# A change to a kernel

A Trainium2 kernel in raw Bass. Each change is traced through the code before it is run; then its result is given, and at the end why.

## The inputs

From the reference program:

~~~python
D_MODEL = 1024
BATCH = 1
SEQ = 256
DEPTH = 2
CHUNK = 64
Q_BLOCK = 128
NORM_EPS = 1e-6
NEG_INF = -1e30
N_EVEN = (DEPTH + 1) // 2
N_ODD = DEPTH // 2
RWKV_HEAD_DIM = 64
RWKV_WIDTH = D_MODEL // 2
RWKV_HEADS = RWKV_WIDTH // RWKV_HEAD_DIM
DECAY_LORA = 64
ICLR_LORA = 64
GATE_LORA = 160
RWKV_GN_EPS = 1e-5 * RWKV_HEAD_DIM
RWKV_SPLITS = (RWKV_WIDTH, 2 * RWKV_WIDTH, 3 * RWKV_WIDTH,
               3 * RWKV_WIDTH + DECAY_LORA, 3 * RWKV_WIDTH + DECAY_LORA + ICLR_LORA)
RWKV_COLS = 3 * RWKV_WIDTH + DECAY_LORA + ICLR_LORA + GATE_LORA
S5_WIDTH = D_MODEL - RWKV_WIDTH
S5_GROUP = 16
S5_GROUPS = S5_WIDTH // S5_GROUP
S5_STATE = 64
S5_DT_MIN = 1e-3
S5_DT_MAX = 1e-1
IN_COLS = RWKV_COLS + S5_WIDTH
MIX_WIDTH = RWKV_WIDTH + S5_WIDTH
DIFF_HEAD_DIM = 64
DIFF_V_DIM = 2 * DIFF_HEAD_DIM
DIFF_HEADS = D_MODEL // DIFF_V_DIM
DIFF_WIDTH = DIFF_HEADS * DIFF_V_DIM
MEM_LEN = 256
MEM_HEADS = 4
MEM_HEAD_DIM = D_MODEL // MEM_HEADS
D_FF = 2816
N_EXPERTS = 8
TOP_K = 2
def setup_inputs(seed=0):
    out = dict(first_inputs(seed))
    for name, value in second_inputs(seed + 1).items():
        if name != "x":
            out[name + "_2"] = value
    return out
def setup_inputs(seed=0):
    import zlib
    import numpy as np
    out = dict(_drawn_inputs(seed))
    spreads = {}
    factors = {'norm_xattn': 4.277,
     'norm_mem': 3.4,
     'xa_q_gain': 3.645,
     'xa_k_gain': 3.684,
     'rw_k_k': 7.463,
     's5_lam_re': 200.0,
     's5_b_glu': 2.719,
     'da_lam_q1': 25.817,
     'q_norm_2': 3.664,
     'conv_b_2': 5.832,
     'da_q_gain': 4.366,
     'da_k_gain': 4.727,
     'da_lam_k2': 4.632,
     'da_sub_gain': 4.121,
     'moe_b_router': 16.68}
    for name, (base, spread) in spreads.items():
        noise = np.random.default_rng([zlib.crc32(name.encode()), seed]).standard_normal(out[name].shape)
        drawn = base * np.exp(spread * noise) if base else spread * noise
        out[name] = jnp.asarray(drawn.astype(out[name].dtype))
    for name, factor in factors.items():
        out[name] = (out[name] * factor).astype(out[name].dtype)
    return out
~~~

## The kernel

This version passes the check below. Parts that the changes do not touch are left out, as marked.

~~~python
from contextlib import ExitStack
import numpy as np
import concourse.bass as bass
from concourse import mybir
F32 = mybir.dt.float32
F32R = mybir.dt.float32r
ALU = mybir.AluOpType
ACT = mybir.ActivationFunctionType
AX_X = mybir.AxisListType.X
P = 128
T = 256
TT = T // P
D = 1024
# ... lines 14 to 17 left out
CHUNK = 2048
D_FF = 2816
FT = D_FF // P
N_EXPERTS = 8
# ... lines 22 to 52 left out
    rows = [strict, upto, folded, -upto]
    half = np.arange(64)
# ... lines 55 to 58 left out
    rows.append(np.tile(np.eye(64, dtype=f), (2, 1)))
    c["chunk_masks"] = np.concatenate(rows, 1)
    half = 16
# ... lines 62 to 80 left out
        self.sem, self.base, self.total = sem, 0, 0
    def tick(self, n=1):
        self.total += n
        return n
    def at(self, n):
        return self.base + n
# ... lines 87 to 90 left out
def build(nc, ins, out, stop):
    with ExitStack() as ctx:
# ... lines 93 to 108 left out
        SCRATCH = 33600
        scratch = sb("scratch", SCRATCH)
# ... lines 111 to 113 left out
        bank = [both[:, 0], both[:, 1]]
# ... lines 115 to 119 left out
        def take(*shape):
            n = int(np.prod(shape))
            v = scratch[:, used[0]:used[0] + n]
            used[0] += n
            assert used[0] <= SCRATCH, used[0]
            names = " ".join(f"a{k}" for k in range(len(shape)))
            if len(shape) == 1:
                return v
            return v.rearrange(f"p ({names}) -> p {names}", **{f"a{k}": shape[k] for k in range(len(shape))})
# ... lines 129 to 141 left out
        block = ctx.enter_context(nc.Block())
        def end_phase():
            phases[0] += 1
            n = 4 * phases[0]
            for body in (block.tensor, block.vector, block.scalar, block.gpsimd):
                @body
                def _(eng):
                    eng.drain().then_inc(fence.sem, 1)
                    eng.wait_ge(fence.sem, n)
# ... lines 151 to 183 left out
        def ordered(eng, s, ins_):
            ins_.then_inc(s.sem, s.tick())
            eng.wait_ge(s.sem, s.total)
        act_own, dve_own = sig("act_own"), sig("dve_own")
# ... lines 188 to 192 left out
        at = [0]
# ... lines 194 to 227 left out
        at[0] = 2 * P
# ... lines 229 to 245 left out
        NORM_AT = OP_AT - 5 * T - 8
# ... lines 247 to 252 left out
        x_col = scratch[:, NORM_AT + 2 * T:NORM_AT + 2 * T + 8]
# ... lines 254 to 320 left out
        def wide_rows(pe, c, half, banks, x, between=None):
# ... lines 322 to 344 left out
            def _(pool):
                for n in range(1, count):
                    pool.wait_ge(x_squared.sem, x_squared.at(n + 1))
                    if n > 1:
                        pool.wait_ge(x_gathered.sem, x_gathered.at(n - 1))
                    pool.tensor_tensor(x_sum, x_sum, x_sq[:, n % 2], ALU.add).then_inc(x_gathered.sem, x_gathered.tick())
# ... lines 351 to 363 left out
        def sum_x(pe, full=True, rows=False):
# ... lines 365 to 371 left out
        def root_x(act, full=True, rows=False, load=False):
# ... lines 373 to 402 left out
            def _(pe):
                if begun:
                    banks = [begun[1]] + [next_bank(pe) for _ in range(3)]
                    weights.need(pe, c0 + 1)
                    out_share(pe, c0, 0, banks[0], (EARLY,), ready)
                    for n in (1, 3):
                        out_share(pe, c0, n, banks[n], range(EARLY + 1), ready)
                    for n in (0, 1, 3):
                        out_share(pe, c0, n, banks[n], range(EARLY + 1, DT - 1), ready)
                    for n, ks in ((0, (DT - 1,)), (1, (DT - 1,)), (2, range(DT)), (3, (DT - 1,))):
                        marks.append(out_share(pe, c0, n, banks[n], ks, ready))
                for n in range(len(marks), DT):
                    marks.append(tile3(pe, c0 + n // 2, n % 2 * P, o_parts, ready if n == 0 else None))
            @block.vector
            def _(dve):
                for n in range(DT):
                    dve.wait_ge(tiles_done.sem, marks[n])
                    dve.tensor_tensor(h[:, n], bank[(first + n) % 4][:, 0:T], h[:, n], ALU.add)\
                       .then_inc(evicted.sem, evicted.tick())
                    if n:
                        carry_lo(dve, n - 1, gain, plain)
                    if n % 2 == 0 and n:
                        weights.lower(dve, c0 + n // 2 - 1 + SPLITS)
                carry_lo(dve, DT - 1, gain, plain)
                weights.lower(dve, c0 + 3 + SPLITS)
            @block.scalar
            def _(act):
                for n in range(DT):
                    act.wait_ge(evicted.sem, first + n + 1)
                    carry_hi(act, n, gain, plain)
                    carry_square(act, n)
                    if n == 0 and early is not None:
                        early(act)
                    if n % 2:
                        weights.upper(act, c0 + n // 2 + SPLITS)
# ... lines 438 to 440 left out
            def _(dve):
                for b in range(4):
                    dve.wait_ge(tiles_done.sem, made[b])
                    dve.tensor_tensor(h[:, 2 * b:2 * b + 2], banks[b][:, :].rearrange("p (a b) -> p a b", a=2),
                                      h[:, 2 * b:2 * b + 2], ALU.add).then_inc(h_new.sem, h_new.tick())
                    if b < 3 and used_up[b] is not None:
                        weights.lower(dve, used_up[b])
                    for q in range(2):
                        carry_lo(dve, 2 * b + q, gain, False)
                weights.lower(dve, used_up[3])
            @block.scalar
            def _(act):
                for b in range(4):
                    if b < 3 and used_up[b] is not None:
                        weights.upper(act, used_up[b])
                    act.wait_ge(h_new.sem, h_new.at(b + 1))
                    for q in range(2):
                        carry_hi(act, 2 * b + q, gain, False)
                    for q in range(2):
                        carry_square(act, 2 * b + q)
                weights.upper(act, used_up[3])
# ... lines 462 to 653 left out
            def _(pool):
                pool.memset(no_bias, 0.0).then_inc(cleared.sem, cleared.tick())
# ... lines 656 to 772 left out
        def up_and_down(xp, acts, c0, free, ready, after=None, wide=False, begin=None, emptied=None,
                        by_token=None):
# ... lines 775 to 874 left out
        def swiglu(plan_, gain_next):
# ... lines 876 to 884 left out
            def free(pe, n):
# ... lines 886 to 909 left out
            def _(pool):
                for i in range(0, FT, 2):
                    for j in (i, i + 1):
                        pool.wait_ge(gated.sem, gated.at(j + 1))
                        if j >= 2:
                            pool.wait_ge(multiplied.sem, multiplied.at(j - 1))
                        pool.tensor_tensor(sgr[:, j % 2], sg[:, j % 2], x_root, ALU.mult)\
                            .then_inc(widened.sem, widened.tick())
                    for j in (i, i + 1):
                        rest_of_act(pool, j, prod, acts)
# ... lines 920 to 944 left out
            def _(act):
                act.dma_start(dst, ins[name]).then_inc(s_.sem, s_.tick(16))
# ... lines 947 to 961 left out
            def _(pool):
                pool.memset(kz, 0.0).then_inc(cleared.sem, cleared.tick())
                pool.wait_ge(consts_in.sem, consts_in.at(16))
                for hd in range(DT):
                    pool.tensor_scalar(bias[:, hd], distance, -8.0 * 2.0 ** (-8.0 * (hd + 1) / DT), None, ALU.mult)\
                        .then_inc(cleared.sem, cleared.tick())
# ... lines 968 to 1110 left out
            def _(act):
                for n in range(DT):
                    act.wait_ge(arrived.sem, n // 2 + 1)
                    carry_hi(act, n, gain, False)
                    carry_square(act, n)
                weights.upper(act, first_chunk + 2)
            @block.vector
            def _(dve):
                weights.lower(dve, first_chunk + 2)
# ... lines 1120 to 1154 left out
            def _(act):
                if load:
                    act.preload_act_table_set(LN_EXP)
                for b in range(4):
                    act.wait_ge(tiles_done.sem, made[b])
                    act.activation(pairs[b], bank[4 + b][:, :].rearrange("p (a b) -> p a b", a=2), ACT.Square)\
                       .then_inc(x_squared.sem, x_squared.tick())
                    if upper and b < 3:
                        upper(act, b)
                act.wait_ge(x_summed.sem, x_summed.at(1))
                ordered(act, act_own, act.activation(x_log, sums, ACT.Ln, scale=1.0 / D, bias=misc[:, EPS_COL:EPS_COL + 1]))
                act.activation(x_root, x_log, ACT.Exp, scale=-0.5).then_inc(x_rooted.sem, x_rooted.tick())
            @block.vector
            def _(dve):
                for b in range(3):
                    if b:
                        dve.wait_ge(x_squared.sem, x_squared.at(b + 1))
                        if b > 1:
                            dve.wait_ge(x_gathered.sem, x_gathered.at(b - 1))
                        dve.tensor_tensor(pairs[0], pairs[0], pairs[b], ALU.add)\
                           .then_inc(x_gathered.sem, x_gathered.tick())
                    if lower:
                        lower(dve, b)
            @block.tensor
            def _(pe):
                pe.wait_ge(x_gathered.sem, x_gathered.at(2))
                for q in range(2):
                    pe.matmul(sums, ones[:], y[:, q], start=q == 0, stop=False)
                pe.wait_ge(x_squared.sem, x_squared.at(4))
                for q in range(2):
                    mm = pe.matmul(sums, ones[:], y[:, 6 + q], start=False, stop=q == 1)
                mm.then_inc(x_summed.sem, x_summed.tick())
                stay_on(pe, (tile_no[0] + 1) % 4, 13)
        def add_y(y, root, post, after, src=None):
            added, scaled = sig("h_added"), sig("y_scaled")
            @block.vector
            def _(dve):
                dve.wait_ge(x_rooted.sem, root)
                for n in range(DT + 2):
                    if n < DT:
                        dve.scalar_tensor_tensor(out=y[:, n], in0=src(n) if src else y[:, n], scalar=post(n), in1=x_root, op0=ALU.mult,
                                                 op1=ALU.mult).then_inc(scaled.sem, scaled.tick())
                    m = 0 if n == 0 else n - 1
                    if n != 1 and m < DT:
                        dve.wait_ge(scaled.sem, scaled.at(m + 1))
                        dve.tensor_tensor(h[:, m], h[:, m], y[:, m], ALU.add).then_inc(added.sem, added.tick())
                    if n == 1:
                        after(dve, 0)
                    if n > 2:
                        after(dve, n - 2)
# ... lines 1205 to 1212 left out
            def _(dve):
                weights.lower(dve, left)
            @block.scalar
            def _(act):
                for n in range(DT):
                    act.wait_ge(added.sem, added.at(n + 1))
                    carry_hi(act, n, gain, False)
                    carry_square(act, n)
                weights.upper(act, left)
# ... lines 1222 to 1228 left out
            def _(dve):
                weights.lower(dve, left + 1)
                weights.lower(dve, left + 2)
            @block.scalar
            def _(act):
                for n in range(DT):
                    act.wait_ge(added.sem, added.at(n + 1))
                    carry_hi(act, n, gain, False, x_first)
                    carry_square(act, n)
                weights.upper(act, left + 1)
                weights.upper(act, left + 2)
# ... lines 1240 to 1258 left out
        def hybrid(l, plan_, wide):
# ... lines 1260 to 1280 left out
            root, gates = take(2, T), take(4, TT, 6)
# ... lines 1282 to 1287 left out
            def _(act):
                act.dma_start(row_f, ins["b_f_2"][l:l + 1].to_broadcast([P, 6])).then_inc(consts_in.sem, consts_in.tick(16))
# ... lines 1290 to 1299 left out
            c_, f_, a_ = plan_["c"], plan_["f"], plan_["a"]
# ... lines 1301 to 1315 left out
            def _(pool):
                pool.wait_ge(evicted.sem, base + place["kr", 0] + 1)
                pool.memset(spread, 0.0).then_inc(cleared.sem, cleared.tick())
# ... lines 1319 to 1418 left out
            def _(dve):
                dve.wait_ge(x_rooted.sem, x_rooted.at(1))
                for kind, n in order:
# ... lines 1422 to 1440 left out
                    elif kind == "fv" or kind == "av":
                        dst, r = fv if kind == "fv" else av, x_col[:, 2 * n:2 * n + 1]
                        if kind == "fv":
                            dve.scalar_tensor_tensor(out=z[:, n], in0=b[:, 384:390], scalar=r, in1=row_f, op0=ALU.mult,
                                                     op1=ALU.add).then_inc(dve_own.sem, dve_own.tick())
# ... lines 1446 to 1478 left out
                    if key == ("fv", 1):
                        dve.wait_ge(dve_own.sem, dve_own.total)
# ... lines 1481 to 1498 left out
                    if key == ("sw", 2):
                        dve.tensor_copy(mk[64:96], mq[64:96, 4:5].to_broadcast([32, 4, T])).then_inc(normed.sem, normed.tick())
# ... lines 1501 to 1649 left out
        def conv_ffn(l, plan_, gain, x_first):
# ... lines 1651 to 1668 left out
            def free(pe, n):
# ... lines 1670 to 1776 left out
            def _(pool):
                for i in range(FT):
                    rest_of_act(pool, i, prod, acts)
# ... lines 1780 to 1783 left out
        def finish_rows(made, y):
# ... lines 1785 to 1812 left out
            def _(pool):
                for t in range(TT):
                    pool.wait_ge(squared.sem, squared.at(2 * t + 1))
                    pool.tensor_scalar(eps[:, t:t + 1], sums[:, 2 * t:2 * t + 1], EPS, None, ALU.add)\
                        .then_inc(based.sem, based.tick())
# ... lines 1818 to 1834 left out
            def store(eng, n):
                t, half = divmod(n, 2)
                eng.wait_ge(added.sem, added.at(n + 1))
# ... lines 1838 to 1840 left out
            def _(act):
                store(act, 2)
                act.wait_ge(stored.sem, stored.at(64))
# ... lines 1844 to 1886 left out
        def front(y, k0, v0, mixed):
# ... lines 1888 to 1895 left out
            wide = take(2, 4, P)
# ... lines 1897 to 1937 left out
            copied = []
            def vector_load(eng, piece, s_):
                a_, n, off, w_, src = piece
                return eng.dma_start(tables[a_ % P:a_ % P + n, a_ // P, off:off + w_], src).then_inc(s_.sem, 16)
            def later_loads(sp, last):
                for i, n in enumerate(("s5_b_re", "s5_b_im")):
                    sp.dma_start(bn[:, i], ins[n][0].rearrange("(j two) p i -> (two p) j i", two=2)).then_inc(loaded.sem, 16)
# ... lines 1945 to 1955 left out
            def _(pool):
                pool.memset(tables, 0.0).then_inc(cleared.sem, cleared.tick())
                pool.memset(ones[:], 1.0).then_inc(cleared.sem, cleared.tick())
                for c_, v_ in ((EPS_COL, EPS), (ZERO_COL, 0.0), (GN_COL, 1e-5 * 64), (RS_COL, 9 * LN2), (ONE_COL, 1.0)):
                    pool.memset(misc[:, c_:c_ + 1], v_).then_inc(cleared.sem, cleared.tick())
            @block.sync
            def _(sp):
                sp.wait_ge(cleared.sem, cleared.at(1))
                for piece in first:
                    vector_load(sp, piece, vectors_in)
                    vectors_in.tick(16)
            @block.vector
            def _(dve):
                for n in range(2 * DT):
                    if n == DT:
                        dve.wait_ge(turned.sem, turned.at(n + 1))
                        dve.tensor_copy(col[:, 0:P], bank[4][:, 0:P]).then_inc(dve_own.sem, dve_own.tick())
                    dve.wait_ge(turned.sem, turned.at(n + 1 + n // DT))
                    dve.tensor_copy((h, memn)[n // DT][:, n % DT], bank[n % 4][:, 0:T]).then_inc(dve_own.sem, dve_own.tick())
                    copied.append(dve_own.total)
                dve.wait_ge(dve_own.sem, dve_own.total)
            @block.scalar
            def _(act):
# ... lines 1979 to 2000 left out
                def square(t):
                    act.wait_ge(dve_own.sem, copied[t])
# ... lines 2003 to 2005 left out
                for t in range(DT):
                    act.wait_ge(dve_own.sem, copied[DT + t])
# ... lines 2008 to 2012 left out
            def _(pe):
                pe.wait_ge(consts_in.sem, consts_in.at(48))
                pe.wait_ge(rows_in.sem, rows_in.at(16))
                for n in range(2 * DT):
# ... lines 2017 to 2020 left out
                    if n >= 4:
                        pe.wait_ge(dve_own.sem, copied[n - 4])
# ... lines 2023 to 2149 left out
            def _(pool):
                pool.memset(wide, 0.0).then_inc(zeroed.sem, zeroed.tick())
                pool.memset(ct[:, 0:2], 0.0).then_inc(zeroed.sem, zeroed.tick())
                for t in range(DT):
                    pool.wait_ge(k_rooted.sem, k_rooted.at(t // 4 + 1))
                    pool.tensor_tensor(k0[:, t], k0[:, t], krs[:, t // 2], ALU.mult).then_inc(k_normed.sem, k_normed.tick())
# ... lines 2156 to 2240 left out
            def _(dve):
                def o(i_):
                    ordered(dve, dve_own, i_)
# ... lines 2244 to 2320 left out
                for p in range(S // 2):
# ... lines 2322 to 2327 left out
                    dve.tensor_tensor(pa, src, cc, ALU.mult).then_inc(dve_own.sem, dve_own.tick())
# ... lines 2329 to 2332 left out
                    dve.tensor_tensor(pa[:, :, 0], pa[:, :, 0], pb[:, :, 1], ALU.add).then_inc(dve_own.sem, dve_own.tick())
                    o(dve.tensor_tensor(pa[:, :, 1], pa[:, :, 1], pb[:, :, 0], ALU.subtract))
                    for part in range(2):
                        for x in range(2):
                            j = 2 * p + x
                            dve.tensor_tensor_scan(pa[:, x, part], mag[:, j:j + 1].to_broadcast([P, T]), pa[:, x, part], 0.0,
                                                   ALU.mult, ALU.add).then_inc(dve_own.sem, dve_own.tick())
                    dve.wait_ge(dve_own.sem, dve_own.total)
                    if p >= 3:
                        dve.wait_ge(used_state.sem, used_state.at((p - 3) // 2 + 1))
                    dve.tensor_tensor(pairs[p][0], pa, cc, ALU.mult).then_inc(dve_own.sem, dve_own.tick())
# ... lines 2344 to 2353 left out
        def rwkv(y, v0, mixed, late, plan_):
# ... lines 2355 to 2372 left out
            def _(pool):
                pool.memset(resets, 1.0).then_inc(reset_in.sem, reset_in.tick())
                pool.wait_ge(reset_in.sem, reset_in.at(1))
                pool.memset(resets.rearrange("p j (c t) -> p j c t", c=CH)[:, :, :, 0:1], 0.0)\
                    .then_inc(reset_in.sem, reset_in.tick())
# ... lines 2378 to 2380 left out
            raised_e, mixed_rk, turned, copied = sig("rw_exps"), sig("rw_rk"), sig("turned"), sig("copied")
# ... lines 2382 to 2389 left out
            def _(pe):
# ... lines 2391 to 2435 left out
                pe.wait_ge(copied.sem, copied.at(2))
# ... lines 2437 to 2454 left out
            def _(act):
# ... lines 2456 to 2467 left out
                for cc in range(CH):
                    act.wait_ge(turned.sem, turned.at(cc + 1))
                    act.activation(vt[:, cc], bank[6 + cc][:, :], ACT.Copy).then_inc(copied.sem, copied.tick())
# ... lines 2471 to 2500 left out
            def _(dve):
                def o(i_):
                    ordered(dve, dve_own, i_)
# ... lines 2504 to 2514 left out
                dve.tensor_tensor(et, cen, ld, ALU.subtract).then_inc(cut.sem, cut.tick())
# ... lines 2516 to 2598 left out
            def _(pe):
# ... lines 2600 to 2709 left out
                def updates_out(cc):
                    pe.wait_ge(trimmed.sem, trimmed.at(2 * cc + 2))
                    for hd in range(H):
                        j, s, rows = hd // 2, slice(hd * 64, hd * 64 + 64), rows_of_head(hd)
# ... lines 2714 to 2753 left out
                for hd in range(H):
                    s = slice(hd * 64, hd * 64 + 64)
# ... lines 2756 to 2776 left out
            def _(dve):
                def o(i_):
                    ordered(dve, dve_own, i_)
                def normed(cc, j0, j1):
                    ts, js = slice(cc * P, (cc + 1) * P), slice(j0, j1)
# ... lines 2782 to 2784 left out
                def first_masking(gr):
                    dve.wait_ge(blocks_made.sem, blocks_made.at(2 * gr + 2))
                    src, dst = first_four(gr, 0)
                    mk = masks[:, 2][:, None, None, :].to_broadcast([P, 2, 2, P])
                    dve.tensor_tensor(dst, src, mk, ALU.mult).then_inc(masked.sem, masked.tick())
                def second_masking(gr):
                    dve.wait_ge(second_in.sem, second_in.at(gr + 1))
                    part = ar[:, 4 * gr:4 * gr + 4, 1]
                    dve.tensor_tensor(part, part, masks[:, 3][:, None, :].to_broadcast([P, 4, P]), ALU.mult)\
                       .then_inc(trimmed.sem, trimmed.tick())
                def masking(n, q):
                    gr = n - 4
                    dve.wait_ge(blocks_made.sem, blocks_made.at(2 * n + q + 1))
                    mk = masks[:, 0:2].rearrange("p i t -> p (i t)")[:, None, :].to_broadcast([P, 2, 2 * P])
# ... lines 2799 to 2802 left out
                for gr in range(NG):
                    first_masking(gr)
                    dve.wait_ge(masked.sem, masked.at(gr + 1))
                    ordered(dve, dve_own, dve.tensor_tensor(xt[:, 4 * gr:4 * gr + 4], ar[:, 4 * gr:4 * gr + 4, 0, 0:64], mask(0),
                                                            ALU.mult))
                    dve.tensor_tensor(xt[:, 4 * gr:4 * gr + 4], xt[:, 4 * gr:4 * gr + 4],
                                      unit[:, None, :].to_broadcast([P, 4, 64]), ALU.add)\
                       .then_inc(seeded.sem, seeded.tick())
                for n in range(LV * NG + 1):
                    if n < LV * NG:
                        lv, gr = divmod(n, NG)
# ... lines 2814 to 2817 left out
                    if n >= 1:
# ... lines 2819 to 2822 left out
                        dve.tensor_tensor(pp[:, k_ % 2], unit[:, None, :].to_broadcast([P, 4, 64]),
                                          four(bank[k_ % 2][:, 0:T]), ALU.subtract).then_inc(p_ready.sem, p_ready.tick())
# ... lines 2825 to 2831 left out
                    if n % 4 == 2 and n < 16:
# ... lines 2833 to 2835 left out
                        dve.tensor_scalar(g[:, n // 4], g[:, n // 4], colv("rw_ln_w", 1, n // 4), None, ALU.mult)\
                           .then_inc(dve_own.sem, dve_own.tick())
# ... lines 2838 to 2840 left out
                dve.tensor_tensor(y_parts[1][:, 1], gu, y_parts[1][:, 0].bitcast(F32), ALU.subtract)\
# ... lines 2842 to 2852 left out
                dve.tensor_tensor(state, bank[2][:, 0:T].rearrange("p (j s) -> p j s", j=4),
                                  carried[:, :, None].to_broadcast([P, 4, 64]), ALU.mult).then_inc(s_ready.sem, s_ready.tick())
                dve.wait_ge(dve_own.sem, dve_own.total)
                dve.wait_ge(rooted.sem, rooted.at(1))
                normed(0, 0, 4).then_inc(dve_own.sem, dve_own.tick())
# ... lines 2858 to 2860 left out
                for u in range(2):
                    dve.wait_ge(y_hi.sem, y_hi.at(u + 2))
                    dve.tensor_tensor(y_parts[0][:, 1, 2 * u:2 * u + 2], ya[:, 2 * u:2 * u + 2],
                                      y_parts[0][:, 0, 2 * u:2 * u + 2].bitcast(F32), ALU.subtract)\
# ... lines 2865 to 2867 left out
            def _(act):
# ... lines 2869 to 2872 left out
                def roots(cc):
                    ts = slice(cc * P, (cc + 1) * P)
                    act.wait_ge(summed.sem, summed.at(cc + 1))
                    ordered(act, act_own, act.activation(rstd[:, :, ts], four(bank[2 + cc][:, :]), ACT.Ln, scale=1.0 / 64,
# ... lines 2877 to 2879 left out
                act.activation(whole[upper, :, 0:64], unit[upper][:, None, :].to_broadcast([64, CH * H, 64]), ACT.Copy, scale=0.0)
# ... lines 2881 to 2892 left out
                for k_ in range(LV * NG):
                    lv, gr = divmod(k_, NG)
                    act.wait_ge(q_made.sem, q_made.at(k_ + 1))
                    part = lower if lv == LV - 1 else slice(0, P)
# ... lines 2897 to 2936 left out
        def moe(c0, o_ready, gain, gain_next):
            release(0)
            E = N_EXPERTS
            mark, xt_at = used[0], used[0]
            xt_parts = [take_parts("xt_hi", TT, D),
                        nc.alloc_sbuf_tensor_at("xt_lo", [P, TT, D], F32R, offset=memn_at)]
            minus = take_parts("minus", P)
            slots, before = take(T), take(P)
            lg, row_b = take(TT, E), take(E)
            eq, one, two, two_l = (take(TT, E) for _ in range(4))
            pick, gates, place, scaled_gates = (take(TT, E) for _ in range(4))
            choice, share = take(TT, 2, 2), take(2, 2)
# ... lines 2949 to 2954 stand in the diff
            consts_in, cleared, gathered_rows = sig("consts_in"), sig("cleared"), sig("rows_in")
            def tables(act):
                act.wait_ge(cleared.sem, cleared.total)
                for dst, name in ((wr[:, :, 0:E], "router_view"), (row_b[0:1], "moe_b_router"), (before, "c_before"), (slots, "c_slots")):
                    act.dma_start(dst, ins[name]).then_inc(consts_in.sem, consts_in.tick(16))
            def router(pe, ks):
                for k in ks:
                    mm = pe.matmul(bank[4][32 * (k % 4):32 * (k % 4) + 32, 0:T], wr[:, k], x[:, k], start=k < 4, stop=k >= 4,
# ... lines 2963 to 2966 left out
            def _(pool):
                pool.wait_ge(evicted.sem, tile_no[0] + 1)
                pool.memset(wr, 0.0).then_inc(cleared.sem, cleared.tick())
            out_and_carry(c0, o_ready, gain, True, tables, last_square=False)
            all_squares, free = x_squared.total, tile_no[0]
            turned, copied, routed, chosen, placed = (sig(n) for n in ("turned", "copied", "routed", "chosen", "placed"))
# ... lines 2973 to 2978 stand in the diff
                    half, t = divmod(n, 2)
                    for m in range(4):
                        mm = pe.transpose(bank[(free + n) % 4][:, m * P:(m + 1) * P], x[:, 4 * half + m, t * P:(t + 1) * P],
                                          ident[:])
                    mm.then_inc(turned.sem, turned.tick())
                pe.wait_ge(consts_in.sem, consts_in.total)
                pe.matmul(bank[6][:, 0:E], ones[0:1, :], row_b[0:1, :], start=True, stop=True)
                pe.wait_ge(x_hi.sem, arrived + 4)
                router(pe, range(4))
                pe.wait_ge(evicted.sem, free - 2)
# ... lines 2989 to 3000 left out
                for t in range(TT):
                    mm = pe.matmul(bank[5][:, t * E:(t + 1) * E], by_expert[:, t * P:(t + 1) * P], pick_expert, start=True,
# ... lines 3003 to 3007 left out
                pe.wait_ge(chosen.sem, chosen.at(1))
                picks = pick.rearrange("p t e -> p (t e)")
                pe.matmul(bank[7][:, 0:TT * E], before, picks, start=True, stop=False, skip_group_check=True)
                pe.matmul(bank[7][:, E:TT * E], ones[:], pick[:, 0], start=False, stop=True, skip_group_check=True)\
                  .then_inc(placed.sem, placed.tick())
# ... lines 3013 to 3026 stand in the diff
            def _(dve):
                def o(i_):
                    ordered(dve, dve_own, i_)
                def wide(v_):
                    return v_[:, :, None].to_broadcast([P, TT, E])
                def first_of(hit, src, dst):
                    o(dve.tensor_tensor(eq, src, wide(hit), ALU.is_equal))
                    o(dve.tensor_tensor_scan(two_l.rearrange("p t e -> p (t e)"), restart.rearrange("p t e -> p (t e)"),
                                             eq.rearrange("p t e -> p (t e)"), 0.0, ALU.mult, ALU.add))
                    o(dve.scalar_tensor_tensor(out=dst, in0=two_l, scalar=1.0, in1=eq, op0=ALU.is_le, op1=ALU.mult))
                dve.tensor_scalar(minus[:], ident[:], -1.0, None, ALU.mult)
                dve.memset(restart[:, 0], 1.0)
# ... lines 3039 to 3047 stand in the diff
                    o(dve.scalar_tensor_tensor(out=lg[:, t], in0=bank[5][:, t * E:(t + 1) * E], scalar=x_col[:, 2 * t:2 * t + 1],
                                               in1=row_l, op0=ALU.mult, op1=ALU.add))
                o(dve.tensor_reduce(top[:, 0], lg, AX_X, ALU.max))
                first_of(top[:, 0], lg, one)
                o(dve.scalar_tensor_tensor(out=lg, in0=one, scalar=MASKED, in1=lg, op0=ALU.mult, op1=ALU.add))
                o(dve.tensor_reduce(top[:, 1], lg, AX_X, ALU.max))
                first_of(top[:, 1], lg, two)
                dve.tensor_tensor(pick, one, two, ALU.add).then_inc(chosen.sem, chosen.tick())
                dve.tensor_tensor(top[:, 2], top[:, 1], top[:, 0], ALU.subtract).then_inc(chosen.sem, chosen.tick())
                dve.wait_ge(chosen.sem, chosen.at(3))
                o(dve.tensor_scalar(top[:, 4], top[:, 3], 1.0, None, ALU.add))
# ... lines 3059 to 3073 stand in the diff
            gt = take(TT, T)
            release(gt_at)
            from_slot = take_parts("from_slot", T)
            release(gt_at + TT * T)
            sg_at = used[0]
            sg, prod = take(2, 512), take(2, 512)
# ... lines 3080 to 3087 left out
            xg_parts = [take_parts("xg_hi", DT, T),
                        nc.alloc_sbuf_tensor_at("xg_lo", [P, DT, T], F32R, offset=ring_at + 4 * ROUND * CHUNK)]
# ... lines 3090 to 3094 left out
            weight_hi = take_parts("weight_hi", AHEAD, CHUNK)
            weight_lo = take_parts("weight_lo", AHEAD, CHUNK)
# ... lines 3097 to 3131 left out
            def loads(sp, last):
                for n in range(E * NC):
                    e, m = divmod(n, NC)
# ... lines 3135 to 3139 left out
                for m in range(NC - ROUND, NC):
                    last[m % ROUND] = (weights_lo.sem, free_base + (E - 1) * NC + m + 1)
                last[ROUND] = (weights_lo.sem, free_base + E * NC)
            plan.append(loads)
            for s_ in range(ROUND):
                slot_use[s_] += E * per_slot
            plans = [hybrid_chunks(l) for l in range(2)]
            ahead = plans[0]["c"]
            def part_at(name, start):
                return nc.alloc_sbuf_tensor_at(name, [P, CHUNK], F32R, offset=start)[:]
# ... lines 3150 to 3157 left out
            def lower_ahead(dve, n):
                dve.wait_ge(weights.rounded.sem, n + 1)
                hi, lo = weights.home(n)
                dve.tensor_tensor(lo, ring[:, weights.chunks[n].slot], hi.bitcast(F32), ALU.subtract)\
                   .then_inc(weights.rest.sem, 1)
            def carry_rest(dve, n):
                dve.wait_ge(x_hi.sem, carried[0] + n + 1)
                dve.scalar_tensor_tensor(out=x_parts[:, 1, n], in0=h[:, n], scalar=gain_next(n),
                                         in1=x_parts[:, 0, n].bitcast(F32), op0=ALU.mult, op1=ALU.subtract)\
                   .then_inc(x_lo.sem, 1)
            def wait(eng, s_, e, n):
                eng.wait_ge(s_.sem, e * per[s_] + (s_.base + n))
            def pair_wait(eng, s_, pair, n):
                eng.wait_ge(s_.sem, s_.base + pair * of_pair[s_] + n)
            def chunk_in(eng, e, m, next_=0):
                s_ = m % ROUND
                eng.wait_ge(landed[s_].sem, e * (16 * per_slot) + 16 * (use0[s_] + m // ROUND + 1 + next_ * per_slot))
            def crowded(eng):
                return eng.value_load(crowd[0:1, 0:1].bitcast(mybir.dt.int32), min_val=0, max_val=1)
            def experts(eng, body):
                for e in range(E):
                    body(e, e % 2, e == 0, e == E - 1)
            def make_slots(dve, pair):
                for q in range(2):
                    e = 2 * pair + q
                    for t in range(TT):
                        i_ = dve.tensor_scalar(to_slot[:, t, q * P:(q + 1) * P], slots[:, 0:P], place[:, t, e:e + 1],
# ... lines 3185 to 3190 stand in the diff
                for q in range(2):
                    e = 2 * pair + q
                    for t in range(TT):
                        i_ = dve.tensor_scalar(choice[:, t, q, 0:1], ones[:, 0:1], scaled_gates[:, t, e:e + 1], None, ALU.mult)
                i_.then_inc(one_hot.sem, 1)
            def all_slots(dve, e):
# ... lines 3197 to 3201 left out
                for t in range(TT):
                    dve.tensor_scalar(scaled_slot[:, t], to_slot[:, t].bitcast(F32), choice[:, t, 0, 1:2], None, ALU.mult)
                    i_ = dve.tensor_scalar(to_token[:, t], to_slot[:, t].bitcast(F32), gates[:, t, bass.ds(e, 1)], None,
                                           ALU.mult)
                i_.then_inc(g_ready.sem, 1)
            def expert_products(pe, e):
                wait(pe, g_ready, e, 1)
                for m in range(DT):
                    if m >= 4:
                        wait(pe, g_fetched, e, m - 3)
                    for t in range(TT):
                        for c_ in range(2):
                            mm = pe.matmul(bank[4 + m % 4][:, 0:T], xt_parts[c_][:, t, m * P:(m + 1) * P].bitcast(F32),
                                           scaled_slot[:, t], start=t == 0 and c_ == 0, stop=t == TT - 1 and c_ == 1)
# ... lines 3216 to 3295 left out
            def gather(pe, c_, banks, counts_read=False):
                for b in range(4):
                    if counts_read and banks[b] == 6:
                        pair_wait(pe, one_hot, 0, 2)
                    for q in range(2):
                        m = 2 * b + q
                        for t in range(TT):
                            mm = pe.matmul(bank[banks[b]][:, q * T:(q + 1) * T], xt_parts[c_][:, t, m * P:(m + 1) * P],
                                           to_slot[:, t], start=t == 0, stop=t == TT - 1)
                    mm.then_inc(gathered.sem, 1)
            def shares(pe, b):
                for q in range(2):
                    for t in range(TT):
                        mm = pe.matmul(bank[b][:, 2 * q:2 * q + 2], to_slot[:, t, q * P:(q + 1) * P].bitcast(F32),
                                       choice[:, t, q], start=t == 0, stop=t == TT - 1)
# ... lines 3311 to 3324 left out
            def to_tokens(pe, b, dst):
                for q in range(2):
                    for c_ in range(2):
                        mm = pe.matmul(dst[:, q * T:(q + 1) * T], ye_parts[:, c_, (2 * b + q) * P:(2 * b + q + 1) * P],
                                       from_slot[:], start=c_ == 0, stop=c_ == 1)
# ... lines 3330 to 3335 left out
            def pe_fast(pe):
# ... lines 3337 to 3346 left out
                def body(e, odd, first, last):
# ... lines 3348 to 3377 left out
                    for i in range(ET // 2):
# ... lines 3379 to 3385 left out
                        for half, kk in (((0, 0), (0, 1), (1, 0), (1, 1)) if ending else ((0, 0), (1, 0), (0, 1), (1, 1))):
                            k = 2 * i + kk
                            mm = three(pe, bank[4 + half][:, :], [acts_parts[:, c_, k] for c_ in range(2)],
# ... lines 3389 to 3459 left out
            def dve_fast(dve):
                def lower(e, m, odd, next_=0):
                    wait(dve, weights_hi, e, m + 1 + next_ * NC)
                    at_ = slot(m, odd + next_)
                    dve.tensor_tensor(weight_lo[:, at_], ring[:, m % ROUND], weight_hi[:, at_].bitcast(F32), ALU.subtract)\
# ... lines 3465 to 3478 left out
                def body(e, odd, first, last):
                    for m in range(NC):
# ... lines 3481 to 3501 left out
                        if m in turned_:
                            j = turned_[m]
                            wait(dve, acts_hi, e, j + 1)
                            dve.tensor_tensor(acts_parts[:, 1, 4 * j:4 * j + 4],
                                              bank[6 + j % 2][:, :].rearrange("p (a b) -> p a b", b=P),
                                              acts_parts[:, 0, 4 * j:4 * j + 4].bitcast(F32), ALU.subtract)\
# ... lines 3508 to 3513 left out
                for half in range(2):
                    wait(dve, y_out, E - 1, half + 1)
                    c_ = slice(half * 512, (half + 1) * 512)
                    dve.tensor_tensor(ye_parts[:, 1, c_], bank[4 + half][:, :], ye_parts[:, 0, c_].bitcast(F32), ALU.subtract)\
                       .then_inc(y_last.sem, 1)
                for b in range(4):
                    add_back(E, b, bank[(6, 7, 4, 5)[b]][:, :], b - 3, h_back)
# ... lines 3521 to 3526 left out
            def _(pe):
# ... lines 3528 to 3530 left out
                pe.wait_ge(rested.sem, rested.at(4))
# ... lines 3532 to 3540 left out
                with nc.body("crowded_products", valid_engines=[pe.engine]):
                    pair_wait(pe, fetched, 0, 5)
                    with pe.Fori(0, E) as e:
# ... lines 3544 to 3547 left out
            def _(act):
# ... lines 3549 to 3556 left out
                with act.Else():
                    shares_in(act, 0, 9, FIRST_HI[0])
                    with act.Fori(0, E) as e:
                        expert_copies(act, e)
                    for n in range(2):
                        upper_ahead(act, ahead + n)
            @block.vector
            def _(dve):
                dve.wait_ge(counted.sem, counted.at(1))
                make_slots(dve, 0)
# ... lines 3567 to 3578 stand in the diff
                    dve_fast(dve)
                with dve.Else():
                    dve.wait_ge(weights_hi.sem, weights_hi.base + 2)
                    pair_wait(dve, gathered, 0, 9)
                    with dve.Fori(0, E) as e:
# ... lines 3584 to 3589 left out
            for s_, n in per.items():
                s_.tick(E * n)
            for s_, n in of_pair.items():
                s_.tick(E // 2 * n)
# ... lines 3594 to 3612 left out
        for l, p_ in enumerate(plans):
            ready = hybrid(l, p_, True)
            y = scratch[:, 0:DT * T].rearrange("p (a b) -> p a b", a=DT)
            x_first = parts_at(3 * CHUNK, f"x_first{l}", 2, DT, T)
            left = p_["o"] + 3 + SPLITS
            places = [parts_at(a, f"home{l}{n}", CHUNK)[:, :] for n, a in enumerate((CHUNK, 2 * CHUNK, OP_AT, 0))]
# ... lines 3619 to 3628 left out
        def _(sp):
            last = [(None, None)] * RING
            for c in plan:
                if callable(c):
                    c(sp, last)
                    continue
                if last[c.slot][0] is not None:
                    sp.wait_ge(*last[c.slot])
                sp.dma_start(c.dst, c.src).then_inc(landed[c.slot].sem, 16)
                last[c.slot] = c.release
            y(sp)
# ... lines 3640 to 3646 left out
def kernel(**inputs):
# ... lines 3648 to 3652 left out
    given += [("c_" + n, np.ascontiguousarray(a)) for n, a in const_arrays().items()]
# ... lines 3654 to 3661 left out
~~~

## The check

Each version is built for the chip and then run in the instruction-level simulator with its race detector on. The run must end, and the outputs must be finite and agree with the reference within bounds. A version can fail by a data race, a semaphore race, a deadlock, NaN or inf, wrong values, a read of memory that it has not written, or a refusal by the build. The simulator fills memory that was never written with NaN and refuses most reads of bytes that still belong to an earlier tile. The race detector takes semaphore waits and drains, with what follows from them, as order. Queue order serves between TensorE's matmuls and transposes, except in the row-tile case below; on another engine it does not order a compute instruction's write after an earlier compute instruction's read, whatever the distance. It also counts as data races, when nothing orders them, two engines on one PSUM bank and 32-partition quadrant, reads included; two matmuls from different row tiles of one tiling mode into one bank and quadrant; and two Pool instructions in which different Q7 cores both read or both write the same 16 partitions, the cores being counted from each operand's start partition. A wait on an engine's compute instruction covers its earlier compute instructions. Most reads of SBUF or PSUM bytes last written under another tensor's name are refused, padding included.

## Change 1, to the kernel above

~~~diff
--- before.py
+++ after.py
@@ -2949,6 +2949,7 @@
             count, crowd = take(E), take(E)
             top = take(8, TT)
             routing = used[0]
+            last_rows = scratch[:, SCRATCH - CHUNK:SCRATCH - CHUNK + 1024].rearrange("p (a b) -> p a b", a=2)
             x, row_l = x_plain, take(E)
             wr, by_expert, pick_expert, restart = take(DT, 32), take(T), take(E), take(TT, E)
             assert used[0] <= NORM_AT
@@ -2973,6 +2974,12 @@
             rested, crowd_known, counted = sig("scaled"), sig("moe_crowd"), sig("moe_counted")
             arrived = flow["x_hi"]
             rebase()
+            def rest_of_rows(eng, n, rows):
+                half, t = divmod(n, 2)
+                c_ = slice(half * 512, (half + 1) * 512)
+                eng.wait_ge(copied.sem, copied.at(n + 1 if n < 2 else n + 3))
+                eng.tensor_tensor(xt_parts[1][:, t, c_], rows, xt_parts[0][:, t, c_].bitcast(F32), ALU.subtract)\
+                   .then_inc(rested.sem, rested.tick())
             @block.tensor
             def _(pe):
                 def turns(n):
@@ -3013,14 +3020,21 @@
                 for t in range(TT):
                     mm = pe.matmul(bank[6][:, 0:E], ones[:], pick[:, t], start=t == 0, stop=t == TT - 1)
                 mm.then_inc(placed.sem, placed.tick())
+            @block.gpsimd
+            def _(pool):
+                for n in range(2, 4):
+                    rest_of_rows(pool, n, last_rows[:, n - 2])
             @block.scalar
             def _(act):
-                root_x(act, full=False, rows=True)
                 for n in range(4):
+                    if n == 2:
+                        root_x(act, full=False, rows=True)
                     half, t = divmod(n, 2)
                     act.wait_ge(turned.sem, turned.at(n + 1))
                     act.activation(xt_parts[0][:, t, half * 512:(half + 1) * 512], bank[(free + n) % 4][:, :], ACT.Copy)\
                        .then_inc(copied.sem, copied.tick())
+                for n in range(2, 4):
+                    act.activation(last_rows[:, n - 2], bank[(free + n) % 4][:, :], ACT.Copy).then_inc(copied.sem, copied.tick())
                 act.wait_ge(chosen.sem, chosen.at(2))
                 act.activation(top[:, 3], top[:, 2], ACT.Exp).then_inc(chosen.sem, chosen.tick())
             @block.vector
@@ -3039,9 +3053,11 @@
                 dve.memset(restart[:, 1:TT, 0:1], 0.0)
                 dve.memset(restart[:, 1:TT, 1:E], 1.0)
                 o(dve.tensor_reduce(pick_expert, ident[:].rearrange("p (q e) -> p e q", q=4)[:, 0:E], AX_X, ALU.add))
+                rest_of_rows(dve, 0, bank[free % 4][:, :])
                 dve.wait_ge(routed.sem, routed.at(1))
                 dve.tensor_copy(by_expert, bank[4][:, 0:T]).then_inc(gathered_rows.sem, gathered_rows.tick())
                 o(dve.tensor_copy(row_l, bank[6][:, 0:E]))
+                rest_of_rows(dve, 1, bank[(free + 1) % 4][:, :])
                 dve.wait_ge(routed.sem, routed.at(2))
                 dve.wait_ge(x_rooted.sem, x_rooted.at(1))
                 for t in range(TT):
@@ -3059,15 +3075,16 @@
                 o(dve.reciprocal(top[:, 5], top[:, 4]))
                 o(dve.tensor_tensor(top[:, 6], top[:, 3], top[:, 5], ALU.mult))
                 o(dve.tensor_tensor(gates, one, wide(top[:, 5]), ALU.mult))
-                o(dve.tensor_tensor(two, two, wide(top[:, 6]), ALU.mult))
-                o(dve.tensor_tensor(gates, gates, two, ALU.add))
-                rows_root = x_col[:, 0:4].rearrange("p (t two) -> p t two", two=2)[:, :, 0:1]
-                o(dve.tensor_tensor(scaled_gates, gates, rows_root.to_broadcast([P, TT, E]), ALU.mult))
-                for q in range(2):
-                    dve.tensor_copy(choice[:, :, q, 1:2], rows_root)
                 dve.wait_ge(placed.sem, placed.at(1))
                 dve.tensor_copy(place, bank[7][:, 0:TT * E].rearrange("p (t e) -> p t e", t=TT))\
                    .then_inc(counted.sem, counted.tick())
+            def rest_of_gates(dve):
+                rows_root = x_col[:, 0:4].rearrange("p (t two) -> p t two", two=2)[:, :, 0:1]
+                ordered(dve, dve_own, dve.tensor_tensor(two, two, top[:, 6, :, None].to_broadcast([P, TT, E]), ALU.mult))
+                ordered(dve, dve_own, dve.tensor_tensor(gates, gates, two, ALU.add))
+                ordered(dve, dve_own, dve.tensor_tensor(scaled_gates, gates, rows_root.to_broadcast([P, TT, E]), ALU.mult))
+                for q in range(2):
+                    dve.tensor_copy(choice[:, :, q, 1:2], rows_root)
             release(routing)
             to_slot = take_parts("to_slot", TT, T)
             gt_at = used[0]
@@ -3185,6 +3202,7 @@
                                                pick[:, t, e:e + 1], ALU.is_equal, ALU.mult)
                 i_.then_inc(one_hot.sem, 1)
                 if pair == 0:
+                    rest_of_gates(dve)
                     dve.wait_ge(placed.sem, placed.at(2))
                     dve.tensor_scalar(count, bank[6][:, 0:E], float(CROWD), None, ALU.is_gt)\
                        .then_inc(counted.sem, counted.tick())
@@ -3567,12 +3585,6 @@
                 dve.wait_ge(counted.sem, counted.at(2))
                 ordered(dve, dve_own, dve.tensor_reduce(crowd[:, 1:2], count, AX_X, ALU.max))
                 dve.tensor_copy(crowd[:, 0:1].bitcast(mybir.dt.int32), crowd[:, 1:2]).then_inc(crowd_known.sem, crowd_known.tick())
-                for n in range(4):
-                    half, t = divmod(n, 2)
-                    c_ = slice(half * 512, (half + 1) * 512)
-                    dve.wait_ge(copied.sem, copied.at(n + 1))
-                    dve.tensor_tensor(xt_parts[1][:, t, c_], bank[(free + n) % 4][:, :], xt_parts[0][:, t, c_].bitcast(F32), ALU.subtract)\
-                       .then_inc(rested.sem, rested.tick())
                 dve.wait_ge(crowd_known.sem, crowd_known.at(1))
                 many = crowded(dve)
                 with dve.If(many == 0):
~~~

### Trace

1. The hunks in order.
 - H1: `last_rows`, a view of `scratch` at columns 33600-2048 = 31552 to 32576, shape [P, 2, 512].
 - H2: helper `rest_of_rows`, which waits on `copied`, writes `xt_parts[1]` and increments `rested`.
 - H3: a new Pool block for n = 2, 3. On ScalarE, `root_x` moves between copies 1 and 2, and two PSUM-to-`last_rows` copies are added.
 - H4: VectorE takes n = 0 and n = 1 early, around the `by_expert` and `row_l` copies.
 - H5: the end of the gate arithmetic moves out of the routing block into `rest_of_gates`.
 - H6: `make_slots(dve, 0)` calls `rest_of_gates` after the `one_hot` increment.
 - H7: the old four-trip VectorE loop is removed.

2. `copied` counts. ScalarE makes increments 1 to 4 in the loop over n and 5, 6 for `last_rows`. The helper waits `copied.at(n + 1 if n < 2 else n + 3)`: n=0 gives 1, n=1 gives 2, n=2 gives 5, n=3 gives 6. Value 5 comes with `last_rows[:, 0]`, and the high part of n=2 was increment 3, earlier on the same engine. All increments come from one engine in order, so no other increment can meet these waits.

3. `rested` counts. Pool makes two and VectorE two, in either interleaving. The only printed wait is `pe.wait_ge(rested.sem, rested.at(4))`. Four is the sum of all increments, so it is met only when both engines have finished. The ticks total four as before, so later bases agree.

4. Is the Pool instruction legal? `last_rows` and both `xt_parts` are SBUF. The Trainium skill's PSUM page says GpSimd cannot touch PSUM; the change copies PSUM to SBUF first for this reason. Shapes are [P, 512] for all three operands, and the high part is bitcast to F32. Pool writes `xt_lo[:, 0, 512:1024]` for n=2 (half 1, t 0) and `xt_lo[:, 1, 512:1024]` for n=3. VectorE writes columns 0:512 for t = 0, 1. The four blocks are disjoint and cover everything. All Pool operands start at partition 0, so each core keeps its own 16 partitions.

5. Who owns columns 31552 to 32576? `places` puts a CHUNK-sized home at `OP_AT`, so `OP_AT` + 2048 must fit in 33600 and `OP_AT` is at most 31552. `NORM_AT = OP_AT - 5 * T - 8`, with its 1288 columns, then ends at `OP_AT`, below `last_rows`. The routing buffers satisfy `assert used[0] <= NORM_AT`. So `x_col`, `x_root` and the routing buffers do not overlap `last_rows`. An older tenant there was read by TensorE before the transposes; ScalarE writes only after `turned.at(4)`, and a wait on an engine's compute instruction covers its earlier compute instructions. The write and the Pool read both go through `scratch`, so the name agrees.

6. Does a later tenant overwrite `last_rows` before Pool reads it? `weight_hi` and `weight_lo` are taken after `sg`, `prod`, `xg_hi` and others. By the printed shapes, if `release(0)` returns the cursor to 0, the columns to the end of `prod` are 2048 + 128 + 256 + 128 + 196 = 2756 at `routing`, then 3268 after `to_slot`, 3780 after `gt`, 5828 after `prod`. `AHEAD` and lines 3080 to 3087 and 3090 to 3094 are left out, so the top of `weight_lo` is unknown. A last slot might reach 31552. VectorE writes `weight_lo`, and its write of the last slot likely follows TensorE's gather, which is behind `rested.at(4)` and hence behind Pool. The early `weight_hi` slots begin far lower. Nothing printed gives a conflict; the exact order on the last slot lies in left-out lines.

7. PSUM banks. VectorE reads bank `free % 4` only after `copied` 1, when ScalarE has finished with that bank; the same holds for bank `free + 1` after `copied` 2. Banks `free + 2` and `free + 3` are now read by ScalarE alone, twice each. TensorE's reuse for gathers: `rested` 4 includes Pool, which waited `copied` 6, so the second ScalarE reads are done too. No bank is shared unordered.

8. Deadlock through the early waits? VectorE now waits `copied` 1 before it emits `gathered_rows`, which TensorE needs for the logits. ScalarE needs `turned` 1 for that. If `turns(0)` came after TensorE's wait on `gathered_rows`, there would be a cycle. The printed order is `router(pe, range(4))`, then `pe.wait_ge(evicted.sem, free - 2)`. That value frees exactly the banks of tiles free-4 and free-3, which are the banks of `turns(0)` and `turns(1)`; these use only m = 0..3, the x tiles already waited for by `arrived + 4`. The calls themselves are in lines left out, but that wait has no other evident use, so both early transposes stand before the second router half. No cycle appears.

9. `root_x` moved. ScalarE now waits `turned` 1 and 2 before it. The transposes do not use the root, and VectorE still waits `x_rooted.at(1)` before `x_col`. ScalarE waits for `chosen.at(2)` only after its last copies, which need `turned` 4; no printed wait shows TensorE's transposes depending on `chosen`. `copied` 1 and 2 no longer imply a finished root, but the only printed users of those values are the `rest_of_rows` calls, which need no root.

10. `xt_lo` at `memn_at` and `xt_hi` are now written earlier. Earlier TensorE readers are covered by `turned`. Which other engines last used the memory region is in left-out lines; nothing printed reads it in this stretch.

11. `rest_of_gates` operands. `two`, `gates`, `scaled_gates`, `choice` and `top` were all taken before `routing`, so `release(routing)` and `to_slot` do not cover them. `top[:, 6]` and `two` were closed by `o(...)`. `top[:, 6, :, None]` is [P, 2, 1], the same broadcast as `wide`. The three tensor operations are each `ordered`. The `choice` loop that reads `scaled_gates` follows and raises `one_hot`, so TensorE's second `one_hot` wait covers the copies into `choice[..., 1:2]`. For VectorE's own reads in `all_slots`, the later `ordered` reduce into `crowd` covers them.

12. `x_col` is now read after `counted` 1. Can its bytes be reused by then? The Else line `dve.wait_ge(weights_hi.sem, weights_hi.base + 2)` suggests that ScalarE rounds two chunks before the branch, perhaps guarded by `counted.at(1)`. If `OP_AT` is 31552, `x_col` is at 30264 + 512 = 30776. The first two `weight_hi` slots start after `xg_hi`; from 5828 + 2048, even several thousand more columns leave them well under 30776. By its printed shape `to_slot` ends at 3268. The read appears safe, though the address of `weight_hi` is not printed.

13. Removed waits. The old loop's `copied` waits move with the work. `crowd_known` keeps its increment and wait, now adjacent, and the wait makes `crowd[:, 0:1]` complete before the register load.

14. Weighing. The counts, banks, operands and gate order all close. The riskiest new access is the late `x_col` read in `rest_of_gates`, which the column positions in step 12 close only if `OP_AT` is 31552; next is the early `copied` 1 wait, closed by `pe.wait_ge(evicted.sem, free - 2)`. The residue is in left-out lines: a race over reused scratch columns would be the likeliest failure. The forecast is a pass.

Verdict before the run: it passes the check (chance of passing: 73 in 100).

### Result

The version passed the check. It also gave the right result on a Trainium2 chip.

## Why change 1 passed

A near version failed with a data race:

~~~text
RaceCondition: Single-core race (core 0)
WRITE(to_slot_9389) without proper synchronization with prior op READ(scratch) which is Pool instruction #116, but this WRITE is only synchronized with Pool instructions through #115.
Prior Instruction I-9315 :  PL TensorTensor wait:S[copied]>=7 out=[dt.float32r@xt_lo_8961_set+512:[[2048, 128], [1, 512]]] in=[dt.float32@scratch_set+3300:[[33600, 128], [1, 512]], dt.float32@xt_hi_8960_set+512:[[2048, 128], [1, 512]]] op=AluOpType.subtract  update:S[scaled]++1
[cut]
~~~

From that version to this one:

~~~diff
--- before.py
+++ after.py
@@ -2950,7 +2950,7 @@
             top = take(8, TT)
             routing = used[0]
+            last_rows = scratch[:, SCRATCH - CHUNK:SCRATCH - CHUNK + 1024].rearrange("p (a b) -> p a b", a=2)
             x, row_l = x_plain, take(E)
             wr, by_expert, pick_expert, restart = take(DT, 32), take(T), take(E), take(TT, E)
-            last_rows = take(2, 512)
             assert used[0] <= NORM_AT
             consts_in, cleared, gathered_rows = sig("consts_in"), sig("cleared"), sig("rows_in")
~~~

The easiest thing to break was the home of the staged rows. Pool reads `last_rows` after `copied.at(5)` and `copied.at(6)`, while VectorE enters `make_slots(dve, 0)` after only `counted.sem`. Nothing printed makes VectorE wait for Pool there, so the rows must lie clear of `to_slot`. The line that does it is `last_rows = scratch[:, SCRATCH - CHUNK:SCRATCH - CHUNK + 1024]`, columns 31552 to 32576.

In the near version `last_rows = take(2, 512)` stood after `routing = used[0]`, and `release(routing)` gave that ground back to `to_slot`. Routing starts at 2756; `row_l`, `wr`, `by_expert`, `pick_expert` and `restart` take 544, so `last_rows` began at 3300. The message shows the Pool read at `scratch_set+3300` and a `to_slot` write synchronized only through Pool #115, not #116. The deciding rule, from the message, is that a write must be ordered after an earlier read of its bytes on another engine.

One gap remains. By its printed shape `to_slot` covers 2756 to 3268, which stops 32 columns short of 3300. The body of `take_parts` is not printed, so likely it rounds or pads the allocation. The cut message does not show the write's range.

The trace in hindsight. The forecast was right. Steps 5 and 6 decided it: `last_rows` at 31552 lies far above `to_slot`, put at 2756 to 3268. The trace closed the placement, but it never set Pool's unordered read against VectorE's `make_slots` writes, and step 14 ranked the late `x_col` read first. "3268 after `to_slot`" rests on the printed shape; the message's race suggests the real extent may be larger. Steps 5, 6, 8, 10 and 12 rested partly on left-out lines: older tenants, the `weight_lo` top, the place of `turns`, the users of the `memn_at` region and the `weight_hi` address. The pass settles these for this build in the simulator; the chip run only shows a right result.

To carry over. When a change moves work to another engine through a staging buffer, check which later allocation gets those bytes after a `release`, and whether its writer waits for the new reader.
